# Two-layer trunk: differential attention with pooling, attention with convolution, gated FFNs

A Trainium2 kernel in raw Bass, and a series of changes to it. Each change is traced through the code, then its result is given.

The kernel takes a 256 by 1024 fp32 sequence through two mixing blocks, each followed by a gated FFN of 11 chunks. Weights arrive as slabs of 2048 columns in three `raw` buffers. The scalar engine copies each slab to `w_hi`, the vector engine writes the remainder to `w_lo` (six slots each), and TensorE multiplies both parts into eight PSUM banks. In attention TensorE makes scores, the vector engine takes maxima and scales probabilities, and the scalar engine does exponentials and most evacuations. Counting semaphores order the engines: `hi_ready`, `lo_ready` and `slab_used` for the slabs, and one per step for the rest, such as `scored`, `nmax_ready`, `exp_done` and `probs_ready`.

## The inputs

The reference program's inputs, by name, type and shape:

~~~text
x: float32 [1, 256, 1024]
norm_mix_g: float32 [2, 1024]
norm_ffn_g: float32 [2, 1024]
norm_final_g: float32 [1024]
ab_w_in: float32 [1, 1024, 2560]
ab_w_out: float32 [1, 1024, 1024]
pool_w: float32 [1, 4, 64, 64]
pool_scale: float32 [1, 256]
diff_lambda: float32 [1, 4, 64]
diff_subln_g: float32 [1, 128]
cd_w_in: float32 [1, 1024, 2816]
cd_w_out: float32 [1, 1024, 1024]
conv_w: float32 [1, 31, 256]
conv_b: float32 [1, 256]
conv_ln_g: float32 [1, 256]
conv_ln_b: float32 [1, 256]
ffn_w_gate: float32 [2, 1024, 2816]
ffn_w_up: float32 [2, 1024, 2816]
ffn_w_down: float32 [2, 2816, 1024]
~~~

## The kernel

This version passes the check below. Parts that the changes do not touch are left out, as marked.

~~~python
import math
from contextlib import ExitStack
import concourse.bass as bass
from concourse import mybir
F32 = mybir.dt.float32
F32R = mybir.dt.float32r
BF16 = mybir.dt.bfloat16
ALU = mybir.AluOpType
ACT = mybir.ActivationFunctionType
AX_X = mybir.AxisListType.X
P = 128
HALVES = 2
EPS = 1e-6
NEG = -1e30
POOL_WINDOWS = (2, 4, 8, 16)
LAM_INIT = 0.8 - 0.6 * math.exp(-0.3 * 0)
IDENT_MADE = 3
MASK_MADE = IDENT_MADE + 3
CONSTS_MADE = MASK_MADE + 1 + sum(1 + (w - 1) for w in POOL_WINDOWS)
CONV_SWISHED = 5
SLAB = 2048
PARTED = 4
FIRST_SLABS = 2
FIRST_PARTS = 3
RAW_SLOTS = 3
SLOTS = 6
LOADS = 2
OUT_ROWS = ((2, 0, 4, 6), (2, 4, 6, 0))
QK_BANKS = (((0, 1), (4, 5), (4, 5)), ((4, 5),) * 3)
Q_FIRST = (0, 3)
R_BANK = 2
SCORE_BANKS = ((0, 1, 2), (0, 1, 2), (6, 4, 5))
PROB_T_BANKS = ((6, 7), (6, 2), (6, 4))
POOL_BANK = 1
OUT_BANK = (3, 7, 5)
Y_BANK = ((3, 7, 6), (3, 7, 7))
def trunk(nc, x, x_cols, norm_mix_g, norm_ffn_g, norm_final_g, params_in, slabs, out):
    SEQ, D = x.shape
    KC = D // P
    POOL = 256
    DFF = 2816
    TAPS = 31
    CONV = 256
    HEADS = 6
    HD = 128
    WIDTH = HEADS * HD
    NCH = DFF // 256
    HALFD = D // 2
    assert SEQ == 2 * P and D == 1024 and DFF % 256 == 0 and POOL == 256 and CONV == 256
    NAT = (4, 5)
# ... lines 51 to 53 left out
    SLABS = ffn0[1] + 3 * NCH
# ... lines 55 to 64 left out
    with ctx:
        def sb(name, shape, dt=F32):
            return ctx.enter_context(nc.sbuf_tensor(name, shape, dt))
        def sem(name):
            return ctx.enter_context(nc.semaphore(name))
# ... lines 70 to 107 left out
        bank = ctx.enter_context(nc.psum_tensor("bank", [P, 8, 512], F32))
# ... lines 109 to 125 left out
        UPAD = 16
# ... lines 127 to 133 left out
        PAD = TAPS - 1
# ... lines 135 to 175 left out
        nmax_ready = sem("nmax_ready")
        exp_done = sem("exp_done")
        probs_ready = sem("probs_ready")
        prob_t = sem("prob_t")
        probT_a = sem("probT_a")
        probT_b = sem("probT_b")
        o_done = sem("o_done")
        o_squared = sem("o_squared")
        o_ready = sem("o_ready")
        y_t = sem("y_t")
        y_hi = sem("y_hi")
        y_lo = sem("y_lo")
        lam_exp = sem("lam_exp")
        branch_t = sem("branch_t")
        branch_act = sem("branch_act")
        branch_dve = sem("branch_dve")
        branch_lo = sem("branch_lo")
        pooled = sem("pooled")
        conv_step = sem("conv_step")
        up_done = sem("up_done")
        tanh_done = sem("tanh_done")
        gated = sem("gated")
        act_ready = sem("act_ready")
        act_t = sem("act_t")
        at_hi = sem("at_hi")
        at_lo = sem("at_lo")
        dve_chain = sem("dve_chain")
        POWS = ([("norm", 0, 0), ("norm", 0, 1)] + [("head", j, 0) for j in range(3)]
                + [("norm", st, hf) for st in (1, 2) for hf in range(2)]
                + [("ln", 0, 0)] + [("norm", st, hf) for st in (3, 4) for hf in range(2)])
        def pow_no(kind, a, b=0):
            return POWS.index((kind, a, b)) + 1
        def slot(s):
            return s % SLOTS
        def norm_no(st, half=0, b=0):
            return 4 * (st - 1) + 2 * half + b
        def part_no(s, p=0):
            return FIRST_PARTS * s + p + 1 if s < FIRST_SLABS else FIRST_SLABS * (FIRST_PARTS - 1) + s + 1
        block = ctx.enter_context(nc.Block())
        @block.sync
        def _(sp):
            def into_slot(s):
                if in_register(s) or s >= RAW_SLOTS:
                    sp.wait_ge(lo_ready, s - RAW_SLOTS + 1)
            def load(s, static_slot=None):
                t = s if static_slot is None else static_slot
                into_slot(s)
# ... lines 223 to 308 left out
        def _(act):
            A = nc.scalar.activation
            def split_hi(s, static_slot=None, turn=None):
                t = s if static_slot is None else static_slot
                act.wait_ge(raw_loaded[t % RAW_SLOTS],
# ... lines 314 to 316 left out
                if static_slot is None and s < PARTED:
                    if s >= FIRST_SLABS:
                        part_his(s)
                    c = slice(FIRST_PARTS * 512 if s < FIRST_SLABS else SLAB // 2, SLAB)
                    A(w_hi[:, s, c], raw[:, s % RAW_SLOTS, c], ACT.Copy).then_inc(hi_ready, 1)
                else:
                    A(w_hi[:, t % SLOTS, :], raw[:, t % RAW_SLOTS, :], ACT.Copy).then_inc(hi_ready, 1)
            def part_his(s, p=0):
                if s < FIRST_SLABS:
                    act.wait_ge(first_loaded[FIRST_PARTS * s + p], 16)
                c = slice(p * 512, (p + 1) * 512) if s < FIRST_SLABS else slice(0, SLAB // 2)
                A(w_hi[:, s, c], raw[:, s % RAW_SLOTS, c], ACT.Copy).then_inc(part_hi, 1)
            def cols_his(*ks):
                for k in ks:
# ... lines 331 to 333 left out
            def split_his(*slabs):
                for s in slabs:
                    if s < SLABS:
                        split_hi(s)
            def norm_squares(st, half):
                for b in range(2):
                    if st == 0:
                        if b == 0:
                            act.wait_ge(x_loaded[half], 16)
                    else:
                        act.wait_ge(h_added, 4 * (st - 1) + 2 * half + b + 1)
                    if b == 1 or half == 1 or st > 0:
                        act.wait_ge(squared, 4 * st + 2 * half + b)
                    A(xn[:, b * HALFD:(b + 1) * HALFD], h[:, half, b * HALFD:(b + 1) * HALFD], ACT.Square,
                      accum_out=sumsq[:, 2 * half + b:2 * half + b + 1]).then_inc(squared, 1)
            def norm_hi(st, half, blocks=(0, 1)):
                for b in blocks:
                    act.wait_ge(normed_t, norm_no(st, half, b) + 1)
                    A(xT_hi[:, half, 4 * b:4 * b + 4, :].rearrange("p k t -> p (k t)"), bank[:, 6 + b, :],
                      ACT.Copy).then_inc(xt_hi, 1)
            def q_evac(g, sub=0):
                l, j = divmod(g, 3)
                if g == 0:
                    act.wait_ge(*((q_done, 1) if sub == 0 else (slab_used, mix0[0] + NAT[0] + 2)))
                    A(qT[:, sub, :], bank[:, Q_FIRST[sub], 0:SEQ], ACT.Copy).then_inc((q_half, q_copied)[sub], 1)
                    return
                act.wait_ge(q_done, g + 1)
                last = A(qT.rearrange("p s t -> p (s t)"), bank[:, QK_BANKS[l][j][0], :], ACT.Copy)
                if l == 1:
                    if j == 0:
                        last.then_inc(q_half, 1)
                    act.wait_ge(slab_used, mix0[l] + NAT[l] + 2 * j + 2)
                    last = A(kT.rearrange("p s t -> p (s t)"), bank[:, 5, :], ACT.Copy)
                last.then_inc(q_copied, 1)
            def exps(l, j):
                g, maps = 3 * l + j, 4 if l == 0 else 2
                scale = [rscale[:, 0:1], rscale[:, 1:2]] if l == 0 else [float(HD) ** -0.5] * 2
                b0, *b1 = SCORE_BANKS[j]
                act.wait_ge(nmax_ready, 2 * g + 1)
                for m in range(maps):
                    last = A(p0[:, m, :], bank[:, b0, m * P:(m + 1) * P], ACT.Exp, bias=nmax[:, m:m + 1],
                             scale=scale[0], accum_out=sums[:, m:m + 1])
                last.then_inc(exp_done, 1)
                act.wait_ge(nmax_ready, 2 * g + 2)
                for m in range(maps):
                    sub, i = divmod(m, maps // 2)
                    c = sub * 256
                    last = A(p1[:, m, :], bank[:, b1[i], c:c + 256], ACT.Exp,
                             bias=nmax[:, 4 + m:5 + m], scale=scale[1], accum_out=sums[:, 4 + m:5 + m])
                last.then_inc(exp_done, 1)
            def probT_evac(l, j):
                g = 3 * l + j
                for hd in range(1 + l):
                    act.wait_ge(prob_t, 2 * g + hd + 1)
                    A(probT[:, hd, :, :].rearrange("p b q -> p (b q)"), bank[:, PROB_T_BANKS[j][hd], 0:3 * P],
                      ACT.Copy).then_inc(probT_a, 1)
            def o_squares(j):
                act.wait_ge(o_done, j + 1)
                for i in range(4):
                    last = A(o_sb[:, i // 2, i % 2, :], bank[:, OUT_BANK[j], i * P:(i + 1) * P], ACT.Square,
                             accum_out=osq[:, i:i + 1])
                last.then_inc(o_squared, 1)
            def y_hi_evac(l, j):
                act.wait_ge(y_t, 3 * l + j + 1)
                A(yT_hi[:, :, 2 + 2 * j:4 + 2 * j, :],
                  bank[:, Y_BANK[l][j], :].rearrange("p (h k t) -> p h k t", h=2, k=2), ACT.Copy).then_inc(y_hi, 1)
            def mix0_act():
                split_his(4, 5)
                for half in range(HALVES):
                    norm_squares(0, half)
                split_his(6)
                for half in range(HALVES):
                    act.wait_ge(pow_done, pow_no("norm", 0, half))
                    act.wait_ge(slab_used, 2)
                    A(v[:, half, 0:512], bank[:, 4 + half, :], ACT.Copy, scale=rstd[:, half:half + 1])\
                        .then_inc(nat_copied, 1)
                for half in range(HALVES):
                    act.wait_ge(slab_used, 4)
                    A(u_sb[:, half, :], bank[:, 6 + half, 0:POOL], ACT.Copy, scale=rstd[:, half:half + 1])
                    A(v[:, half, 512:768], bank[:, 6 + half, 256:512], ACT.Copy, scale=rstd[:, half:half + 1])\
                        .then_inc(nat_copied, 1)
                act.wait_ge(rows_t, 1)
                for i in range(2):
                    last = A(rT[:, i, :], bank[:, R_BANK, 0:SEQ], ACT.Copy)
                last.then_inc(rows_copied, 1)
                split_his(7)
                q_evac(0)
                act.wait_ge(branch_t, 1)
                act.wait_ge(consts, CONSTS_MADE)
                A(u_in[:, :, UPAD:], bank[:, 6, :].rearrange("p (c t) -> p c t", c=2), ACT.Copy).then_inc(branch_act, 1)
                split_his(8)
                q_evac(0, 1)
                act.wait_ge(lam_exp, 1)
                A(lam_t[:, 2:4], lam_t[:, 0:2], ACT.Exp).then_inc(lam_exp, 1)
                split_his(9)
                exps(0, 0)
                split_his(10, 11)
                q_evac(1)
                probT_evac(0, 0)
                o_squares(0)
                exps(0, 1)
                split_his(12, 13)
                q_evac(2)
                y_hi_evac(0, 0)
                probT_evac(0, 1)
                act.wait_ge(branch_t, 2)
                for c in range(2):
                    A(yT_hi[:, :, c, :], bank[:, POOL_BANK, c * 256:(c + 1) * 256].rearrange("p (h t) -> p h t", h=2),
                      ACT.Copy, scale=chan[:, c, TAPS + 3:TAPS + 4]).then_inc(branch_act, 1)
                o_squares(1)
                exps(0, 2)
                y_hi_evac(0, 1)
# ... lines 446 to 451 left out
            def mix1_act():
# ... lines 453 to 456 left out
                def v_evac(half):
                    act.wait_ge(*((nat_done, 2) if half == 0 else (slab_used, m + 4)))
                    A(v[:, half, 0:512], bank[:, 5, :], ACT.Copy).then_inc(nat_copied, 1)
                def last_v_evac(half):
                    act.wait_ge(*((nat_done, 3) if half == 0 else (slab_used, m + 5)))
                    A(v[:, half, 512:768], bank[:, 4 + half, 0:256], ACT.Copy).then_inc(nat_copied, 1)
                gate_tanh(0)
                split_his(m + 4)
# ... lines 465 to 500 left out
                A(yT_hi[:, :, 0:2, :].rearrange("p h c t -> p c h t"),
                  conv_acc.rearrange("p c (h t) -> p c h t", h=2), ACT.Copy, scale=0.5).then_inc(branch_act, 1)
                split_his(f + 2)
            def last_scale(half):
# ... lines 505 to 508 left out
            def ffn_act(l):
                U = 2 * NCH * l
                def tanh(i, half, p):
                    if half == 0:
                        act.wait_ge(up_done, NCH * l + i + 1)
                    else:
                        act.wait_ge(slab_used, up_slab(l, i) + 2)
                    A(tmp_t[:, p, :], bank[:, 4 + p, 0:256], ACT.Tanh, scale=0.5).then_inc(tanh_done, 1)
                def at_hi_evac(n, p, ip, half):
                    act.wait_ge(act_t, U + n + 1)
                    A(actT_hi[:, half, 2 * ip:2 * ip + 2, :].rearrange("p k t -> p (k t)"),
                      bank[:, 6 + p, 0:256], ACT.Copy).then_inc(at_hi, 1)
                f = ffn0[l]
                norm_squares(2 * l + 1, 0)
# ... lines 523 to 544 left out
                    split(1)
                    tanh(i, 1, 1)
                    at_hi_evac(2 * i, 0, p, 0)
                    split(2)
                with act.Fori(2, NCH - 1, 2) as i:
                    chunk(i, 0)
                    chunk(i + 1, 1)
                last = NCH - 1
                nxt, st = f + 3 * NCH, 2 * l + 2
                split_his(nxt - 1)
                tanh(last, 0, 0)
                at_hi_evac(2 * last - 1, 1, 1 - last % 2, 1)
                split_his(nxt)
                at_hi_evac(2 * last, 0, last % 2, 0)
                split_his(nxt + 1)
                norm_squares(st, 0)
                split_his(nxt + 2)
                tanh(last, 1, 1)
                if l == 0:
                    norm_hi(st, 0, (0,))
                at_hi_evac(2 * last + 1, 1, last % 2, 1)
                if l == 0:
                    norm_hi(st, 0, (1,))
                split_his(nxt + 3)
                if l == 1:
                    last_scale(0)
                norm_squares(st, 1)
# ... lines 572 to 575 left out
            act.wait_ge(consts, 1)
            A(lam_t[:, 0:1], power[:, 0:1], ACT.Copy)
            for s in range(FIRST_SLABS):
                for p in range(FIRST_PARTS):
# ... lines 580 to 590 left out
        def _(dve):
            V = nc.vector
            chain = [0]
            def link(ins):
                chain[0] += 1
                ins.then_inc(dve_chain, 1)
                dve.wait_ge(dve_chain, chain[0])
            def split_lo(s, static=None):
                t = s if static is None else static
                parted = static is None and s < PARTED
# ... lines 601 to 604 left out
                V.tensor_tensor(w_lo[:, t % SLOTS, c], raw[:, t % RAW_SLOTS, c],
                                w_hi[:, t % SLOTS, c].bitcast(F32), ALU.subtract).then_inc(lo_ready, 1)
            def part_los(s, p=0):
                dve.wait_ge(part_hi, part_no(s, p))
# ... lines 609 to 611 left out
            def split_los(*slabs):
                for s in slabs:
                    if s < SLABS:
                        split_lo(s)
            def cols_los(*ks):
                for k in ks:
                    if k == 0:
                        dve.wait_ge(cols_loaded[0], 16)
                        V.tensor_scalar(xT_hi[:, :, 0, :], x_in[0].rearrange("p (n t) -> p n t", n=HALVES), gcol[:, 0:1],
                                        None, ALU.mult).then_inc(col0_hi, 1)
                        dve.wait_ge(col0_hi, 1)
                    else:
# ... lines 624 to 627 left out
            def norm_rows():
# ... lines 629 to 638 left out
                link(V.tensor_scalar(rscale[:, :], rstd[:, 0:HALVES], float(64) ** -0.5, None, ALU.mult))
            def norm_add(st, half):
                for b in range(2):
                    if half and b:
                        dve.wait_ge(slab_used, (ffn0[0], mix0[1], ffn0[1], SLABS)[st - 1])
                    else:
                        dve.wait_ge(acc_done, 3 * (st - 1) + 2 * half + b + 1)
                    hp = h[:, half, b * HALFD:(b + 1) * HALFD]
                    V.tensor_tensor(hp, bank[:, 2 * half + b, :], hp, ALU.add).then_inc(h_added, 1)
                    if st == 4:
                        dve.wait_ge(gain_loaded, 16 * st)
                        dve.wait_ge(h_added, 4 * (st - 1) + 2 * half + b + 1)
                        if half:
                            dve.wait_ge((normed, last_scaled)[b], (norm_no(4) + 1, 1)[b])
                        V.tensor_tensor(gained[:, b, :], hp, gain[:, b * HALFD:(b + 1) * HALFD],
                                        ALU.mult).then_inc(gain_used, 1)
            def norm_scale(st, half):
                n = 4 * st + 2 * half
                dve.wait_ge(squared, n + 1)
                link(V.tensor_scalar(meansq[:, half:half + 1], sumsq[:, 2 * half:2 * half + 1],
                                     D * EPS, None, ALU.add))
                dve.wait_ge(squared, n + 2)
                V.tensor_scalar(meansq[:, half:half + 1], meansq[:, half:half + 1],
                                sumsq[:, 2 * half + 1:2 * half + 2], 1.0 / D, ALU.add, ALU.mult)\
                    .then_inc(pow_asked, 1)
                dve.wait_ge(pow_done, pow_no("norm", st, half))
                dve.wait_ge(gain_loaded, 16 * st)
                if st == 4:
                    V.tensor_scalar(h[:, half, 0:HALFD], gained[:, 0, :], rstd[:, half:half + 1], None,
                                    ALU.mult).then_inc(normed, 1)
                    return
                for b in range(2):
                    c = slice(b * HALFD, (b + 1) * HALFD)
                    V.scalar_tensor_tensor(xn[:, c], h[:, half, c], rstd[:, half:half + 1], gain[:, c],
                                           ALU.mult, ALU.mult).then_inc(normed, 1)
            def norm_lo(st, half, blocks=(0, 1)):
                for b in blocks:
                    dve.wait_ge(xt_hi, norm_no(st, half, b) + 1)
                    hi = xT_hi[:, half, 4 * b:4 * b + 4, :].rearrange("p k t -> p (k t)")
                    lo = xT_lo[:, half, 4 * b:4 * b + 4, :].rearrange("p k t -> p (k t)")
                    V.tensor_tensor(lo, bank[:, 6 + b, :], hi.bitcast(F32), ALU.subtract).then_inc(xt_lo, 1)
            def k_evac(g):
                if g == 0:
                    dve.wait_ge(k_done, 1)
                    dve.wait_ge(rows_copied, 1)
                else:
                    dve.wait_ge(slab_used, mix0[0] + NAT[0] + 2 * g + 2)
                V.tensor_tensor(kT.rearrange("p s t -> p (s t)"), bank[:, QK_BANKS[0][g][1], :],
                                rT.rearrange("p s t -> p (s t)"), ALU.mult).then_inc(k_copied, 1)
            def maxima(l, j):
                g, maps = 3 * l + j, 4 if l == 0 else 2
                def negated(c, half):
                    if l == 0:
                        return V.tensor_scalar(nmax[:, c], rmax[:, c], rscale[:, half:half + 1], -1.0, ALU.mult, ALU.mult)
                    return V.tensor_scalar(nmax[:, c], rmax[:, c], -float(HD) ** -0.5, None, ALU.mult)
                b0, *b1 = SCORE_BANKS[j]
                dve.wait_ge(scored, g + 1)
                link(V.reduce_max(rmax[:, 0:maps], bank[:, b0, 0:maps * P].rearrange("p (m k) -> p m k", m=maps),
                                  AX_X))
                negated(slice(0, maps), 0).then_inc(nmax_ready, 1)
                for i in range(maps // 2):
                    o = rmax[:, 4:4 + maps].rearrange("p (s i) -> p i s", s=2)[:, i, :]
                    last = V.reduce_max(o, bank[:, b1[i], :].rearrange("p (m k) -> p m k", m=2), AX_X)
                link(last)
                negated(slice(4, 4 + maps), 1).then_inc(nmax_ready, 1)
            def combine(j):
                for q, pq in ((0, p0), (1, p1)):
                    dve.wait_ge(exp_done, 2 * j + q + 1)
                    c = slice(4 * q, 4 * q + 4)
                    link(V.reciprocal(rsum[:, c], sums[:, c]))
                    link(V.tensor_tensor(rsum[:, c], rsum[:, c], coef[:, c], ALU.mult))
                    for hd in range(2):
                        last = V.tensor_scalar(pq[:, 2 * hd, :], pq[:, 2 * hd, :],
                                               rsum[:, 4 * q + 2 * hd:4 * q + 2 * hd + 1], None, ALU.mult)
                    link(last)
                    for hd in range(2):
                        last = V.scalar_tensor_tensor(
                            pq[:, 2 * hd, :], pq[:, 2 * hd + 1, :],
                            rsum[:, 4 * q + 2 * hd + 1:4 * q + 2 * hd + 2], pq[:, 2 * hd, :], ALU.mult, ALU.add)
                last.then_inc(probs_ready, 1)
            def normalize(j):
                dve.wait_ge(exp_done, 2 * (3 + j) + 2)
                both = lambda t: t[:, :].rearrange("p (q m) -> p q m", q=2)[:, :, 0:2]
                link(V.reciprocal(both(rsum), both(sums)))
                for q, pq in ((0, p0), (1, p1)):
                    for hd in range(2):
                        last = V.tensor_scalar(pq[:, hd, :], pq[:, hd, :], rsum[:, 4 * q + hd:4 * q + hd + 1],
                                               None, ALU.mult)
                last.then_inc(probs_ready, 1)
            def probT_evac(j):
                dve.wait_ge(prob_t, 2 * j + 2)
                V.tensor_copy(probT[:, 1, :, :].rearrange("p b q -> p (b q)"),
                              bank[:, PROB_T_BANKS[j][1], 0:3 * P]).then_inc(probT_b, 1)
            def o_ask(j):
                dve.wait_ge(o_squared, j + 1)
                V.tensor_scalar(osq[:, :], osq[:, :], 1.0 / HD, EPS, ALU.mult, ALU.add).then_inc(pow_asked, 1)
            def o_norm(j):
                dve.wait_ge(pow_done, pow_no("head", j))
                for i in range(4):
                    last = V.scalar_tensor_tensor(o_sb[:, i // 2, i % 2, :], bank[:, OUT_BANK[j], i * P:(i + 1) * P],
                                                  osq[:, i:i + 1], subg[:, :], ALU.mult, ALU.mult)
                last.then_inc(o_ready, 1)
            def y_lo_evac(l, j):
                dve.wait_ge(y_hi, 3 * l + j + 1)
                V.tensor_tensor(yT_lo[:, :, 2 + 2 * j:4 + 2 * j, :],
                                bank[:, Y_BANK[l][j], :].rearrange("p (h k t) -> p h k t", h=2, k=2),
                                yT_hi[:, :, 2 + 2 * j:4 + 2 * j, :].bitcast(F32), ALU.subtract).then_inc(y_lo, 1)
            def prepare():
                dve.wait_ge(params_loaded, 16)
                prod = lam_in[:, :, :].rearrange("p (a b) n -> p a b n", b=2)
                link(V.tensor_tensor(prod[:, :, 0, :], prod[:, :, 0, :], prod[:, :, 1, :], ALU.mult))
                V.reduce_sum(lam_t[:, 0:2], prod[:, :, 0, :], AX_X).then_inc(lam_exp, 1)
                link(V.memset(coef[:, :], 1.0))
                link(V.tensor_scalar(subg[:, :], subg[:, :], 1.0 - LAM_INIT, None, ALU.mult))
                link(V.tensor_scalar(chan_half[:, :, :], chan[:, :, TAPS + 1:TAPS + 3], 0.5, None, ALU.mult))
            def lambda_coef():
                dve.wait_ge(lam_exp, 2)
                link(V.tensor_scalar(lam_t[:, 0:1], lam_t[:, 3:4], lam_t[:, 2:3], -LAM_INIT,
                                     ALU.subtract, ALU.add))
                odd = coef[:, :].rearrange("p (a b) -> p a b", b=2)[:, :, 1]
                link(V.tensor_scalar(odd, odd, lam_t[:, 0:1], None, ALU.mult))
            def pool_means():
                dve.wait_ge(branch_act, 1)
                link(V.tensor_tensor(u_even[:, :, 1:], u_in[:, :, 1:], u_in[:, :, :-1], ALU.add))
                link(V.tensor_tensor(u_odd[:, :, 3:], u_even[:, :, 3:], u_even[:, :, 1:-2], ALU.add))
                link(V.tensor_tensor(u_even[:, 1, 7:], u_odd[:, 1, 7:], u_odd[:, 1, 3:-4], ALU.add))
                link(V.tensor_tensor(u_odd[64:P, 1, 15:], u_even[64:P, 1, 15:], u_even[64:P, 1, 7:-8], ALU.add))
                V.tensor_tensor(dT[0:64, :, :], u_even[0:64, :, UPAD:], per_count[0:64, :, :], ALU.mult)
                link(V.tensor_tensor(dT[64:P, :, :], u_odd[64:P, :, UPAD:], per_count[64:P, :, :], ALU.mult))
                V.tensor_tensor(dT[:, :, :], dT[:, :, :], u_in[:, :, UPAD:], ALU.subtract).then_inc(pooled, 1)
            def mix0_dve():
                split_los(4, 5)
                norm_rows()
                prepare()
                split_los(6)
                k_evac(0)
                split_los(7, 8)
                maxima(0, 0)
                split_los(9)
                lambda_coef()
                combine(0)
                split_los(10)
                probT_evac(0)
                k_evac(1)
                pool_means()
                o_ask(0)
                maxima(0, 1)
                split_los(11)
                o_norm(0)
                combine(1)
                split_los(12)
# ... lines 790 to 794 left out
                for c in range(2):
                    last = V.scalar_tensor_tensor(
                        yT_lo[:, :, c, :], bank[:, POOL_BANK, c * 256:(c + 1) * 256].rearrange("p (h t) -> p h t", h=2),
                        chan[:, c, TAPS + 3:TAPS + 4], yT_hi[:, :, c, :].bitcast(F32), ALU.mult, ALU.subtract)
                last.then_inc(branch_lo, 1)
                o_ask(1)
# ... lines 801 to 827 left out
            def mix1_dve():
# ... lines 829 to 868 left out
                link(last)
                V.tensor_scalar(meansq[:, 2:4], mv[:, :, 1], EPS, None, ALU.add).then_inc(pow_asked, 1)
                normalize(2)
                dve.wait_ge(pow_done, pow_no("ln", 0))
# ... lines 873 to 888 left out
                for half in range(HALVES):
                    last = V.scalar_tensor_tensor(
                        yT_lo[:, half, 0:2, :], conv_acc[:, :, half * P:(half + 1) * P], 0.5,
                        yT_hi[:, half, 0:2, :].bitcast(F32), ALU.mult, ALU.subtract)
                last.then_inc(branch_lo, 1)
            def ffn_dve(l):
                U = 2 * NCH * l
                def activate(n, p):
                    dve.wait_ge(tanh_done, U + n + 1)
                    V.scalar_tensor_tensor(tmp_a[:, p, :], tmp_t[:, p, :], 1.0, bank[:, 4 + p, 0:256],
                                           ALU.add, ALU.mult).then_inc(gated, 1)
                    dve.wait_ge(gated, U + n + 1)
                    V.scalar_tensor_tensor(tmp_a[:, p, :], tmp_a[:, p, :], 0.5, bank[:, 4 + p, 256:512],
                                           ALU.mult, ALU.mult).then_inc(act_ready, 1)
                def at_lo_evac(n, np_, ip, half):
                    dve.wait_ge(at_hi, U + n + 1)
                    hi = actT_hi[:, half, 2 * ip:2 * ip + 2, :].rearrange("p k t -> p (k t)")
                    lo = actT_lo[:, half, 2 * ip:2 * ip + 2, :].rearrange("p k t -> p (k t)")
                    V.tensor_tensor(lo, bank[:, 6 + np_, 0:256], hi.bitcast(F32), ALU.subtract).then_inc(at_lo, 1)
                f = ffn0[l]
                if l == 1:
                    split_los(f + 2)
                norm_add(2 * l + 1, 0)
                norm_scale(2 * l + 1, 0)
                if l == 0:
                    split_los(f + 2)
                norm_lo(2 * l + 1, 0)
                norm_add(2 * l + 1, 1)
                norm_scale(2 * l + 1, 1)
                split_los(f + 3)
                activate(0, 0)
                norm_lo(2 * l + 1, 1)
                split_los(f + 4)
                activate(1, 1)
                at_lo_evac(0, 0, 0, 0)
                split_los(f + 5)
                activate(2, 0)
                split_los(f + 6, f + 7)
                at_lo_evac(1, 1, 1, 0)
                activate(3, 1)
# ... lines 929 to 942 left out
                last = NCH - 1
                nxt, st = f + 3 * NCH, 2 * l + 2
                split_los(nxt - 1)
                activate(2 * last, 0)
                at_lo_evac(2 * last - 1, 1, 1 - last % 2, 1)
# ... lines 948 to 974 left out
        def _(pe):
            T = nc.tensor
# ... lines 977 to 983 left out
            def w_part(s, c0, n):
                return w_hi[:, slot(s), c0:c0 + n], w_lo[:, slot(s), c0:c0 + n]
            def unit(s, static, half, b, width=512, slabs=2, release=False, done=None, st=None,
                     midway=None):
                per = KC // slabs
# ... lines 989 to 1052 left out
            def first_qk_chunk():
                (q0, kb), q1 = QK_BANKS[0][0], Q_FIRST[1]
                first, second = range(KC // 2), range(KC // 2, KC)
                qk_tile(0, 0, 2, kb, 0, first)
                qk_tile(0, 0, 0, q0, 0, first)
                qk_tile(0, 0, 2, kb, 0, second)
                rstd_rows()
                qk_tile(0, 0, 3, kb, 256).then_inc(k_done, 1)
                qk_tile(0, 0, 0, q0, 0, second).then_inc(q_done, 1)
                pool_transposes()
                qk_tile(0, 0, 1, q1, 0, release=True)
            def qk_chunk(l, j, subs=range(4)):
                for sub in subs:
                    if j == 1 - l and sub % 2 == 0:
                        pe.wait_ge(nat_copied, (1, 7)[l] + sub // 2)
                    last = qk_tile(l, j, sub, QK_BANKS[l][j][sub // 2], 256 * (sub % 2), release=sub == 3)
                    if sub == 1:
                        last.then_inc(q_done, 1)
            def scores(l, j):
                g, maps = 3 * l + j, 4 if l == 0 else 2
                b0, *b1 = SCORE_BANKS[j]
                if g == 0:
                    pe.wait_ge(q_half, 1)
                else:
                    pe.wait_ge(q_copied, g + 1)
                if l == 0:
                    pe.wait_ge(k_copied, j + 1)
                if g == 0:
                    pe.wait_ge(consts, MASK_MADE)
                if l == 0:
                    T.matmul(bank[:, b0, :].rearrange("p (m k) -> p m k", m=4), ident_b[:, :], mask_b[:, :, :],
                             start=True, stop=False)
                    def early(i, sub):
                        r, c = slice(64 * i, 64 * i + 64), (2 * sub + i) * P
                        return T.matmul(bank[:, b0, c:c + P], qT[r, sub, 0:P], kT[r, sub, 0:P], start=False, stop=i + sub == 2)
                    def late(i, sub):
                        r, c = slice(64 * i, 64 * i + 64), 256 * sub
                        T.matmul(bank[:, b1[i], c:c + 256], qT[r, sub, P:2 * P], kT[r, sub, :], start=sub == 0, stop=False)
                    early(0, 0)
                    late(1, 0)
                    if g == 0:
                        pe.wait_ge(q_copied, 1)
                    early(0, 1).then_inc(map_scored, 1)
                    late(1, 1)
                    late(0, 0)
                    pe.wait_ge(map_scored, g + 1)
                    early(1, 0)
                    late(0, 1)
                    early(1, 1)
                    for i in range(2):
                        last = T.matmul(bank[:, b1[i], :].rearrange("p (m k) -> p m k", m=2)[:, :, P:2 * P],
                                        ident_b[:, :], mask_b[:, 0:2, :], start=False, stop=True)
                    last.then_inc(scored, 1)
                    return
                T.matmul(bank[:, b0, 0:2 * P].rearrange("p (m k) -> p m k", m=2), ident_b[:, :], mask_b[:, 0:2, :],
                         start=True, stop=False)
                for sub in range(2):
                    T.matmul(bank[:, b0, sub * P:(sub + 1) * P], qT[:, sub, 0:P], kT[:, sub, 0:P], start=False, stop=sub == 1)
                for sub in range(2):
                    T.matmul(bank[:, b1[0], 256 * sub:256 * sub + 256], qT[:, sub, P:2 * P], kT[:, sub, :],
                             start=sub == 0, stop=False)
                T.matmul(bank[:, b1[0], :].rearrange("p (m k) -> p m k", m=2)[:, :, P:2 * P],
                         ident_b[:, :], mask_b[:, 0:2, :], start=False, stop=True).then_inc(scored, 1)
            def attend(l, j, between=None):
                g = 3 * l + j
                step = 2 if l == 0 else 1
                pe.wait_ge(probs_ready, g + 1)
                for hd in range(2):
                    b = PROB_T_BANKS[j][hd]
                    m = step * hd
                    for i, src in enumerate((p0[:, m, :], p1[:, m, 0:P], p1[:, m, P:2 * P])):
                        last = T.transpose(bank[:, b, i * P:(i + 1) * P], src, ident[:, :])
                    last.then_inc(prob_t, 1)
                if between:
                    between()
                for hd in range(2):
                    if l == 0:
                        pe.wait_ge((probT_a, probT_b)[hd], j + 1)
                    else:
                        pe.wait_ge(probT_a, 3 + 2 * j + hd + 1)
                    head = slice((2 * j + hd) * P, (2 * j + hd + 1) * P)
                    if l == 0:
                        o = bank[:, OUT_BANK[j], hd * P:(hd + 1) * P]
                        T.matmul(o, probT[:, hd, 0, :], v[:, 0, head], start=True, stop=True)
                        o = bank[:, OUT_BANK[j], (2 + hd) * P:(3 + hd) * P]
                        T.matmul(o, probT[:, hd, 1, :], v[:, 0, head], start=True, stop=False)
                        last = T.matmul(o, probT[:, hd, 2, :], v[:, 1, head], start=False, stop=True)
                    else:
                        o = bank[:, Y_BANK[1][j], :].rearrange("p (h k t) -> p h k t", h=2, k=2)[:, :, hd, :]
                        T.matmul(o, v[:, 0, head], probT[:, hd, 0:2, :], start=True, stop=False)
                        last = T.matmul(o[:, 1, :], v[:, 1, head], probT[:, hd, 2, :], start=False, stop=True)
                last.then_inc(o_done if l == 0 else y_t, 1)
            def y_transposes(j):
                pe.wait_ge(o_ready, j + 1)
                for i in range(4):
                    last = T.transpose(bank[:, Y_BANK[0][j], i * P:(i + 1) * P], o_sb[:, i // 2, i % 2, :], ident[:, :])
                last.then_inc(y_t, 1)
            def rows_product(s, static, half, b, act_hi, act_lo, first, last_slab):
                pe.wait_ge(lo_ready, s + 1)
                for k in range(2):
                    hi, lo = w_part(static, k * D + b * HALFD, HALFD)
                    last = split_product(bank[:, 2 * half + b, :], act_hi[:, k, :], act_lo[:, k, :],
                                         hi, lo, first and k == 0, last_slab and k == 1)
                if half and b:
                    last.then_inc(slab_used, 1)
                elif last_slab:
                    last.then_inc(acc_done, 1)
            def out_slab(l, o, half, blocks=(0, 1)):
                k0 = OUT_ROWS[l][o]
                for b in blocks:
                    if k0:
                        pe.wait_ge(y_lo, 3 * l + k0 // 2)
                    else:
                        pe.wait_ge(branch_lo, l + 1)
                    if l == 0 and o == 0 and half == 0 and b:
                        pe.wait_ge(branch_lo, 1)
                    rows_product(out0[l] + o, out0[l] + o, half, b, yT_hi[:, half, k0:k0 + 2, :],
                                 yT_lo[:, half, k0:k0 + 2, :], o == 0, o == 3)
            def pool_transposes():
                pe.wait_ge(nat_copied, 4)
                for c in range(2):
                    for half in range(HALVES):
                        last = T.transpose(bank[:, 6, c * 256 + half * P:c * 256 + (half + 1) * P],
# ... lines 1176 to 1207 left out
            def mix(l):
# ... lines 1209 to 1214 left out
                    unit(m + 2, m + 2, 0, 5, done=nat_done, midway=lambda: norm_transposes(st, 1))
                    pe.wait_ge(branch_dve, 2)
                    unit(m, m, 1, 4, release=True, st=st)
                    pe.wait_ge(nat_copied, 5)
                    unit(m + 2, m + 2, 1, 5, release=True)
                    gated_transposes()
                    unit(m + 4, m + 4, 0, 4, 256, 1, done=nat_done)
                    pe.wait_ge(nat_copied, 6)
                    unit(m + 4, m + 4, 1, 5, 256, 1, release=True)
                if l == 0:
                    first_qk_chunk()
                    scores(l, 0)
                    qk_chunk(l, 1)
                    attend(l, 0)
                    scores(l, 1)
                else:
                    qk_chunk(l, 0)
                    pe.wait_ge(q_half, 2)
                    qk_chunk(l, 1, (0,))
                    scores(l, 0)
                    qk_chunk(l, 1, (1, 2, 3))
                    attend(l, 0, lambda: scores(l, 1))
                qk_chunk(l, 2)
                if l == 0:
                    y_transposes(0)
                    attend(l, 1, pool_map)
                    scores(l, 2)
                    out_slab(l, 0, 0)
# ... lines 1243 to 1245 left out
                    out_slab(l, 1, 0, (0,))
                    attend(l, 2, lambda: out_slab(l, 1, 0, (1,)))
                    out_slab(l, 1, 1)
                    out_slab(l, 2, 0, (0,))
# ... lines 1250 to 1274 left out
            def ffn(l):
                U, f = 2 * NCH * l, ffn0[l]
                def up(i, half, n, static, st=None, midway=None):
                    if in_register(n) or n >= 2:
                        pe.wait_ge(act_ready, U + n - 1)
                    unit(up_slab(l, i), static, half, 4 + (half if in_register(i) or i >= 2 else i),
                         release=half == 1, done=up_done, st=st, midway=midway)
                def transposes(n, p):
# ... lines 1283 to 1288 left out
                    last.then_inc(act_t, 1)
                def down(i, n, static, half, ip, first=False, final=False, between=None):
                    pe.wait_ge(at_lo, U + n + 1)
                    for b in range(2):
# ... lines 1293 to 1336 left out
_INS = ["x", "x_cols", "norm_mix_g", "norm_ffn_g", "norm_final_g", "params_in", "slabs"]
def kernel(**inputs):
# ... lines 1339 to 1351 left out
    a["params_in"] = _np.concatenate(
        [a["pool_w"].reshape(2, 2, 64, 64).transpose(1, 2, 0, 3).reshape(128, 128),
         _np.tile(a["diff_subln_g"].reshape(1, 128), (128, 1)), _np.tile(a["diff_lambda"].reshape(1, 256), (128, 1)),
         channel.reshape(2, 128, -1).transpose(1, 0, 2).reshape(128, -1)], axis=1)
    def columns(k0, nk, *blocks):
        return _np.concatenate([m[k0 * 128:(k0 + nk) * 128, c:c + w].reshape(nk, 128, w).transpose(1, 0, 2)
                                for m, c, w in blocks], axis=2).reshape(128, SLAB)
# ... lines 1359 to 1381 left out
    for name in _INS:
        t = _np.ascontiguousarray(a[name])
        arrays[f"in_{name}"] = t
        args.append(nc.dram_tensor(f"in_{name}", t.shape, _mybir.dt.from_np(t.dtype), kind="ExternalInput").ap())
    args.append(nc.dram_tensor("out", a["x"].shape, _mybir.dt.float32, kind="ExternalOutput").ap())
# ... lines 1387 to 1390 left out
~~~

## The check

Each version is built for the chip and then run in the instruction-level simulator with its race detector on. The run must end, and the outputs must be finite and agree with the reference within bounds. A version can fail by a data race (a PSUM bank conflict among them), a semaphore race, a deadlock, NaN or inf, wrong values, a read of memory that it has not written, or a refusal by the build. The simulator fills memory that was never written with NaN and refuses most reads of bytes that still belong to an earlier tile.

## Change 1, to the kernel above

~~~diff
--- before.py
+++ after.py
@@ -421,8 +421,8 @@
                 act.wait_ge(branch_t, 1)
                 act.wait_ge(consts, CONSTS_MADE)
                 A(u_in[:, :, UPAD:], bank[:, 6, :].rearrange("p (c t) -> p c t", c=2), ACT.Copy).then_inc(branch_act, 1)
+                q_evac(0, 1)
                 split_his(8)
-                q_evac(0, 1)
                 act.wait_ge(lam_exp, 1)
                 A(lam_t[:, 2:4], lam_t[:, 0:2], ACT.Exp).then_inc(lam_exp, 1)
                 split_his(9)
@@ -1113,18 +1113,21 @@
                              start=sub == 0, stop=False)
                 T.matmul(bank[:, b1[0], :].rearrange("p (m k) -> p m k", m=2)[:, :, P:2 * P],
                          ident_b[:, :], mask_b[:, 0:2, :], start=False, stop=True).then_inc(scored, 1)
-            def attend(l, j, between=None):
-                g = 3 * l + j
+            def turn_probs(l, j):
                 step = 2 if l == 0 else 1
-                pe.wait_ge(probs_ready, g + 1)
+                pe.wait_ge(probs_ready, 3 * l + j + 1)
                 for hd in range(2):
                     b = PROB_T_BANKS[j][hd]
                     m = step * hd
                     for i, src in enumerate((p0[:, m, :], p1[:, m, 0:P], p1[:, m, P:2 * P])):
                         last = T.transpose(bank[:, b, i * P:(i + 1) * P], src, ident[:, :])
                     last.then_inc(prob_t, 1)
+            def attend(l, j, between=None):
+                turn_probs(l, j)
                 if between:
                     between()
+                weigh_values(l, j)
+            def weigh_values(l, j):
                 for hd in range(2):
                     if l == 0:
                         pe.wait_ge((probT_a, probT_b)[hd], j + 1)
~~~

The change moves `q_evac(0, 1)` ahead of `split_his(8)` on the scalar engine and divides `attend` into `turn_probs` and `weigh_values`, called in the old order. Two things are to be checked: whether the `slab_used` count that `q_evac(0, 1)` awaits is reached without slab 8's `w_hi`, and whether every name that `turn_probs` and `weigh_values` use is bound within its own scope.

`q_evac(0, 1)` waits for `slab_used` at `mix0[0] + NAT[0] + 2`, with `NAT[0]` equal to 4. `k_evac` adds `2 * g` to the same sum for chunk g, so a query/key chunk releases two slabs and this count stands for layer 0's slabs 4 and 5. The release is `qk_tile(0, 0, 1, q1, 0, release=True)`, last in `first_qk_chunk`. `pool_transposes` before it asks for `nat_copied` 4, given by four `v` copies earlier in `mix0_act`. Slab 8 belongs to chunk 2, behind `scores(0, 0)`, and the vector engine reaches `split_los(7, 8)` only after `k_evac(0)`. The count is reached without slab 8.

`turn_probs` binds `step`, `b`, `m` and `last` itself and spells its count `3 * l + j + 1`. `weigh_values` binds `head`, `o` and `last`; neither `g` nor `step` occurs in it. `attend` names a function defined below it, but both are locals of the same enclosing function, and `mix`, the caller, is defined after both. Every name is bound.

Verdict: it passes the check.

Result: the version passed the check.

## Change 2, on top of change 1

~~~diff
--- before.py
+++ after.py
@@ -185,6 +185,8 @@
         y_t = sem("y_t")
         y_hi = sem("y_hi")
         y_lo = sem("y_lo")
+        y_half_hi = sem("y_half_hi")
+        y_half_lo = sem("y_half_lo")
         lam_exp = sem("lam_exp")
         branch_t = sem("branch_t")
         branch_act = sem("branch_act")
@@ -395,6 +397,11 @@
                 last.then_inc(o_squared, 1)
             def y_hi_evac(l, j):
                 act.wait_ge(y_t, 3 * l + j + 1)
+                if (l, j) == (0, 2):
+                    for half in range(HALVES):
+                        A(yT_hi[:, half, 6:8, :].rearrange("p k t -> p (k t)"),
+                          bank[:, Y_BANK[0][2], 256 * half:256 * half + 256], ACT.Copy).then_inc((y_half_hi, y_hi)[half], 1)
+                    return
                 A(yT_hi[:, :, 2 + 2 * j:4 + 2 * j, :],
                   bank[:, Y_BANK[l][j], :].rearrange("p (h k t) -> p h k t", h=2, k=2), ACT.Copy).then_inc(y_hi, 1)
             def mix0_act():
@@ -554,9 +561,8 @@
                 split_his(nxt - 1)
                 tanh(last, 0, 0)
                 at_hi_evac(2 * last - 1, 1, 1 - last % 2, 1)
-                split_his(nxt)
                 at_hi_evac(2 * last, 0, last % 2, 0)
-                split_his(nxt + 1)
+                split_his(nxt, nxt + 1)
                 norm_squares(st, 0)
                 split_his(nxt + 2)
                 tanh(last, 1, 1)
@@ -739,6 +745,14 @@
                                                   osq[:, i:i + 1], subg[:, :], ALU.mult, ALU.mult)
                 last.then_inc(o_ready, 1)
             def y_lo_evac(l, j):
+                if (l, j) == (0, 2):
+                    for half in range(HALVES):
+                        dve.wait_ge(*((y_half_hi, 1), (y_hi, 3))[half])
+                        V.tensor_tensor(yT_lo[:, half, 6:8, :].rearrange("p k t -> p (k t)"),
+                                        bank[:, Y_BANK[0][2], 256 * half:256 * half + 256],
+                                        yT_hi[:, half, 6:8, :].rearrange("p k t -> p (k t)").bitcast(F32),
+                                        ALU.subtract).then_inc((y_half_lo, y_lo)[half], 1)
+                    return
                 dve.wait_ge(y_hi, 3 * l + j + 1)
                 V.tensor_tensor(yT_lo[:, :, 2 + 2 * j:4 + 2 * j, :],
                                 bank[:, Y_BANK[l][j], :].rearrange("p (h k t) -> p h k t", h=2, k=2),
@@ -772,9 +786,9 @@
                 prepare()
                 split_los(6)
                 k_evac(0)
-                split_los(7, 8)
+                split_los(7)
                 maxima(0, 0)
-                split_los(9)
+                split_los(8, 9)
                 lambda_coef()
                 combine(0)
                 split_los(10)
@@ -910,10 +924,10 @@
                     split_los(f + 2)
                 norm_add(2 * l + 1, 0)
                 norm_scale(2 * l + 1, 0)
+                norm_lo(2 * l + 1, 0)
+                norm_add(2 * l + 1, 1)
                 if l == 0:
                     split_los(f + 2)
-                norm_lo(2 * l + 1, 0)
-                norm_add(2 * l + 1, 1)
                 norm_scale(2 * l + 1, 1)
                 split_los(f + 3)
                 activate(0, 0)
@@ -1163,7 +1177,9 @@
             def out_slab(l, o, half, blocks=(0, 1)):
                 k0 = OUT_ROWS[l][o]
                 for b in blocks:
-                    if k0:
+                    if (l, k0, half) == (0, 6, 0):
+                        pe.wait_ge(y_half_lo, 1)
+                    elif k0:
                         pe.wait_ge(y_lo, 3 * l + k0 // 2)
                     else:
                         pe.wait_ge(branch_lo, l + 1)
@@ -1227,8 +1243,10 @@
                 if l == 0:
                     first_qk_chunk()
                     scores(l, 0)
-                    qk_chunk(l, 1)
-                    attend(l, 0)
+                    qk_chunk(l, 1, (0, 1, 2))
+                    turn_probs(l, 0)
+                    qk_chunk(l, 1, (3,))
+                    weigh_values(l, 0)
                     scores(l, 1)
                 else:
                     qk_chunk(l, 0)
~~~

The change evacuates layer 0's last `yT_hi` and `yT_lo` rows by halves, runs `turn_probs(0, 0)` before the last tile of `qk_chunk(0, 1)`, and reorders several slab splits. Two things are to be checked: whether `y_half_hi`, `y_half_lo`, `y_hi` and `y_lo` order every access to each half, and whether `probs_ready` reaches 1 without the slab release in that last tile.

`Y_BANK[0][2]` is 6, so both halves lie in one bank: columns 0 to 255 and 256 to 511. The first scalar copy raises `y_half_hi`, the second `y_hi`. `y_lo_evac(0, 2)` waits for `(y_half_hi, 1)` before half 0 and `(y_hi, 3)` before half 1. By bytes each half is ordered, and `out_slab` awaits `y_half_lo` 1 or `y_lo` 3.

The bank is not ordered. Once `y_half_hi` is 1, the scalar engine goes on to read columns 256 to 511 of bank 6, while the vector engine's first subtract reads columns 0 to 255 on the same 128 partitions. No wait on `y_hi` stands between them. The Trainium skill's page "PSUM — Partial Sum Buffer" forbids two engines in one bank and quadrant at once, even reading disjoint columns. The two reads race.

`probs_ready` 1 comes from `combine(0)`, behind the splits of slabs 8 and 9. Their slots 2 and 3 held slabs 2 and 3, and their loads need `lo_ready` 6 and 7. The release of slabs 6 and 7 is not needed there.

Verdict: it fails with a data race.

Result: the version failed with a data race.

~~~text
PsumBankConflict: PSUM bank conflict (core 0): DVE READ(bank) and the earlier Activation READ(bank) both use PSUM bank 6, partitions 0-31, and nothing orders them: the earlier instruction is Activation instruction #97 and engine DVE is only synchronized with Activation instructions through #96. Two engines may not access one 2048-byte PSUM bank within the same 32-partition quadrant at the same time, reads included and whether or not their bytes overlap (here partitions 0-127 on Activation and 0-127 on DVE): the bank is one single-ported RAM per partition and the hardware does not arbitrate. On trn2 the NEFF runs to completion and NRT reports TRAINIUM_NC_ERROR_TYPE_PSUM_COLLISION (NRT_EXEC_COMPLETED_WITH_ERR, code 1004), a colliding read can return corrupted data and a colliding Activation or DVE write is mostly dropped; measured for every pairing of a PE write, an Activation read or write and a DVE read or write in one block, clean across quadrants and across banks. Order the two with a semaphore wait, or put them on different banks. (neuron-cc's scheduler fences such pairs, in a pass concourse does not run; Tile serializes the accesses to each PSUM bank.)
[cut]
~~~

## Change 3, to the kernel above

~~~diff
--- before.py
+++ after.py
@@ -554,9 +554,8 @@
                 split_his(nxt - 1)
                 tanh(last, 0, 0)
                 at_hi_evac(2 * last - 1, 1, 1 - last % 2, 1)
-                split_his(nxt)
                 at_hi_evac(2 * last, 0, last % 2, 0)
-                split_his(nxt + 1)
+                split_his(nxt, nxt + 1)
                 norm_squares(st, 0)
                 split_his(nxt + 2)
                 tanh(last, 1, 1)
~~~

The change moves `split_his(nxt)` behind `at_hi_evac(2 * last, 0, last % 2, 0)` at the end of `ffn_act`, next to `split_his(nxt + 1)`. Two things are to be checked: whether the `act_t` count which that `at_hi_evac` awaits is reached without slab `nxt`'s `w_hi`, and whether every vector-engine wait on `hi_ready` for slab `nxt` can still be met.

`NCH` is 2816 // 256 = 11, so `last` is 10 and the moved-up evacuation has n = 20, waiting for `act_t` at U + 21. That tile is made by `tanh(last, 0, 0)`, ahead on the scalar engine, and by `activate(2 * last, 0)`, which on the vector engine directly follows `split_los(nxt - 1)`. An FFN takes 33 slabs from `f`, and `nxt` is `f + 3 * NCH`, the first slab behind them. No FFN product uses slab `nxt`, so the count is reached without its `w_hi`.

`hi_ready` rises once per slab, and `split_his(nxt, nxt + 1)` keeps ascending order, so each count still names the same slab. `lo_ready` is read as a slab number in `pe.wait_ge(lo_ready, s + 1)`, so the vector engine also goes upward. It stops for `nxt` only after `split_los(nxt - 1)`, `activate(2 * last, 0)` and `at_lo_evac(2 * last - 1, 1, 1 - last % 2, 1)`, which stand together. Tile 20 is thus made before that stop, and the scalar engine gets through to slab `nxt`. For l = 1, `nxt` is `SLABS` and `if s < SLABS` drops both splits.

Verdict: it passes the check.

Result: the version passed the check.

## Change 4, on top of change 1

This one passes the check and is taken as given; later changes start from it.

~~~diff
--- before.py
+++ after.py
@@ -185,6 +185,7 @@
         y_t = sem("y_t")
         y_hi = sem("y_hi")
         y_lo = sem("y_lo")
+        y_half_lo = sem("y_half_lo")
         lam_exp = sem("lam_exp")
         branch_t = sem("branch_t")
         branch_act = sem("branch_act")
@@ -554,9 +555,8 @@
                 split_his(nxt - 1)
                 tanh(last, 0, 0)
                 at_hi_evac(2 * last - 1, 1, 1 - last % 2, 1)
-                split_his(nxt)
                 at_hi_evac(2 * last, 0, last % 2, 0)
-                split_his(nxt + 1)
+                split_his(nxt, nxt + 1)
                 norm_squares(st, 0)
                 split_his(nxt + 2)
                 tanh(last, 1, 1)
@@ -740,6 +740,13 @@
                 last.then_inc(o_ready, 1)
             def y_lo_evac(l, j):
                 dve.wait_ge(y_hi, 3 * l + j + 1)
+                if (l, j) == (0, 2):
+                    for half in range(HALVES):
+                        V.tensor_tensor(yT_lo[:, half, 6:8, :].rearrange("p k t -> p (k t)"),
+                                        bank[:, Y_BANK[0][2], 256 * half:256 * half + 256],
+                                        yT_hi[:, half, 6:8, :].rearrange("p k t -> p (k t)").bitcast(F32),
+                                        ALU.subtract).then_inc((y_half_lo, y_lo)[half], 1)
+                    return
                 V.tensor_tensor(yT_lo[:, :, 2 + 2 * j:4 + 2 * j, :],
                                 bank[:, Y_BANK[l][j], :].rearrange("p (h k t) -> p h k t", h=2, k=2),
                                 yT_hi[:, :, 2 + 2 * j:4 + 2 * j, :].bitcast(F32), ALU.subtract).then_inc(y_lo, 1)
@@ -772,9 +779,9 @@
                 prepare()
                 split_los(6)
                 k_evac(0)
-                split_los(7, 8)
+                split_los(7)
                 maxima(0, 0)
-                split_los(9)
+                split_los(8, 9)
                 lambda_coef()
                 combine(0)
                 split_los(10)
@@ -910,10 +917,10 @@
                     split_los(f + 2)
                 norm_add(2 * l + 1, 0)
                 norm_scale(2 * l + 1, 0)
+                norm_lo(2 * l + 1, 0)
+                norm_add(2 * l + 1, 1)
                 if l == 0:
                     split_los(f + 2)
-                norm_lo(2 * l + 1, 0)
-                norm_add(2 * l + 1, 1)
                 norm_scale(2 * l + 1, 1)
                 split_los(f + 3)
                 activate(0, 0)
~~~

## Change 5, on top of change 4

~~~diff
--- before.py
+++ after.py
@@ -185,6 +185,7 @@
         y_t = sem("y_t")
         y_hi = sem("y_hi")
         y_lo = sem("y_lo")
+        y_half_hi = sem("y_half_hi")
         y_half_lo = sem("y_half_lo")
         lam_exp = sem("lam_exp")
         branch_t = sem("branch_t")
@@ -396,6 +397,11 @@
                 last.then_inc(o_squared, 1)
             def y_hi_evac(l, j):
                 act.wait_ge(y_t, 3 * l + j + 1)
+                if (l, j) == (0, 2):
+                    for half in range(HALVES):
+                        A(yT_hi[:, half, 6:8, :].rearrange("p k t -> p (k t)"),
+                          bank[:, Y_BANK[0][2], 256 * half:256 * half + 256], ACT.Copy).then_inc((y_half_hi, y_hi)[half], 1)
+                    return
                 A(yT_hi[:, :, 2 + 2 * j:4 + 2 * j, :],
                   bank[:, Y_BANK[l][j], :].rearrange("p (h k t) -> p h k t", h=2, k=2), ACT.Copy).then_inc(y_hi, 1)
             def mix0_act():
@@ -739,9 +745,9 @@
                                                   osq[:, i:i + 1], subg[:, :], ALU.mult, ALU.mult)
                 last.then_inc(o_ready, 1)
             def y_lo_evac(l, j):
-                dve.wait_ge(y_hi, 3 * l + j + 1)
                 if (l, j) == (0, 2):
                     for half in range(HALVES):
+                        dve.wait_ge(*((y_half_hi, 1), (y_hi, 3))[half])
                         V.tensor_tensor(yT_lo[:, half, 6:8, :].rearrange("p k t -> p (k t)"),
                                         bank[:, Y_BANK[0][2], 256 * half:256 * half + 256],
                                         yT_hi[:, half, 6:8, :].rearrange("p k t -> p (k t)").bitcast(F32),
@@ -1170,7 +1176,9 @@
             def out_slab(l, o, half, blocks=(0, 1)):
                 k0 = OUT_ROWS[l][o]
                 for b in blocks:
-                    if k0:
+                    if (l, k0, half) == (0, 6, 0):
+                        pe.wait_ge(y_half_lo, 1)
+                    elif k0:
                         pe.wait_ge(y_lo, 3 * l + k0 // 2)
                     else:
                         pe.wait_ge(branch_lo, l + 1)
@@ -1234,8 +1242,10 @@
                 if l == 0:
                     first_qk_chunk()
                     scores(l, 0)
-                    qk_chunk(l, 1)
-                    attend(l, 0)
+                    qk_chunk(l, 1, (0, 1, 2))
+                    turn_probs(l, 0)
+                    qk_chunk(l, 1, (3,))
+                    weigh_values(l, 0)
                     scores(l, 1)
                 else:
                     qk_chunk(l, 0)
~~~

The change halves `y_hi_evac(0, 2)`, lets `y_lo_evac` and `out_slab` wait per half, and runs `turn_probs(0, 0)` before the last tile of `qk_chunk(0, 1)`. Two things are to be checked: whether the scalar and vector engines' accesses to the two halves of `Y_BANK[0][2]` are safely ordered, and whether `probs_ready` reaches 1 without the slab release in that last tile.

`Y_BANK[0][2]` is 6. The first scalar copy raises `y_half_hi`, and the vector engine's half 0 subtract waits for that alone. It can read bank 6 while the second scalar copy still reads the same bank, which is a fault, though a later one.

`probs_ready` 1 comes from `combine(0)`, behind `split_los(8, 9)`. Slabs 8 and 9 take slots 2 and 3, held before by slabs 2 and 3, so the release of slabs 6 and 7 is not needed.

The diff deletes `dve.wait_ge(y_hi, 3 * l + j + 1)` from the head of `y_lo_evac`, and only the (0, 2) branch gets waits. For (0, 0) the subtract reads bank `Y_BANK[0][0]`, which is 3, and `yT_hi` rows 2 and 3 with no wait on `y_hi` in front. `y_hi_evac(0, 0)` reads bank 3 and writes those rows on the scalar engine. By the Trainium skill's page "PSUM — Partial Sum Buffer", two engines' reads of one bank and quadrant collide. `out_slab` awaits `y_lo` 1 for this step and 3 for half 1 of (0, 2), so the vector engine takes this step earlier and bank 3 races first.

Verdict: it fails with a data race.

Result: the version failed with a data race.

~~~text
PsumBankConflict: PSUM bank conflict (core 0): DVE READ(bank) and the earlier Activation READ(bank) both use PSUM bank 3, partitions 0-31, and nothing orders them: the earlier instruction is Activation instruction #72 and engine DVE is only synchronized with Activation instructions through #69. Two engines may not access one 2048-byte PSUM bank within the same 32-partition quadrant at the same time, reads included and whether or not their bytes overlap (here partitions 0-127 on Activation and 0-127 on DVE): the bank is one single-ported RAM per partition and the hardware does not arbitrate. On trn2 the NEFF runs to completion and NRT reports TRAINIUM_NC_ERROR_TYPE_PSUM_COLLISION (NRT_EXEC_COMPLETED_WITH_ERR, code 1004), a colliding read can return corrupted data and a colliding Activation or DVE write is mostly dropped; measured for every pairing of a PE write, an Activation read or write and a DVE read or write in one block, clean across quadrants and across banks. Order the two with a semaphore wait, or put them on different banks. (neuron-cc's scheduler fences such pairs, in a pass concourse does not run; Tile serializes the accesses to each PSUM bank.)
[cut]
~~~
